# A change to a kernel

A Trainium2 kernel in Tile for eight cores. Each change is traced through the code before it is run; then its result is given, and at the end why.

## The inputs

From the reference program:

~~~python
D_MODEL = 2048
BATCH = 1
SEQ = 512
DEPTH = 1
GRID_W = 64
CTX_LEN = 256
N_MIXERS = 3
N_MOD = 6
EPS = 1e-6
NEG_INF = -1e30
D_FF = 5632
FFN_CONV = 3
CHUNK = 128
A_WIDTH = 2 * D_MODEL
A_GROUPS = 16
NA_HEADS = 16
NA_HEAD_DIM = D_MODEL // NA_HEADS
NA_KH_MAX = 8
NA_KW = 16
RNN_WIDTH = D_MODEL
RNN_HEADS = 16
RNN_HEAD_DIM = RNN_WIDTH // RNN_HEADS
RNN_CONV = 4
RG_C = 8.0
N_A_LAYERS = (DEPTH + N_MIXERS - 1) // N_MIXERS
N_B_LAYERS = (DEPTH + N_MIXERS - 2) // N_MIXERS
N_C_LAYERS = (DEPTH + N_MIXERS - 3) // N_MIXERS
kernel_name = 'hybrid_interleaved_diffusion_block'
_drawn_inputs = setup_float32
def setup_float32(seed: int = 0) -> dict:
    key = jax.random.key(0)
    ks = iter(jax.random.split(key, 32))
    def nrm(shape, scale):
        return jax.random.normal(next(ks), shape, jnp.float32) * scale
    D = D_MODEL
    nA, nB, nC = N_A_LAYERS, N_B_LAYERS, N_C_LAYERS
    a0 = jax.random.uniform(next(ks), (nC, 2, RNN_WIDTH), jnp.float32, 0.9, 0.999)
    s = a0 ** (1.0 / RG_C)
    c_lam = jnp.log(s) - jnp.log1p(-s)
    return {
        'x': nrm((BATCH, SEQ, D), 1.0),
        'c': nrm((BATCH, D), 1.0),
        'ctx': nrm((BATCH, CTX_LEN, D), 1.0),
        'c_ctx': nrm((D,), 1.0),
        'ada_w': nrm((DEPTH, D, N_MOD * D), D ** -0.5),
        'ada_b': nrm((DEPTH, N_MOD * D), 0.02),
        'norm_g': 1.0 + nrm((DEPTH, 2, D), 0.05),
        'ffn_w_up': nrm((DEPTH, D, 2 * D_FF), D ** -0.5),
        'ffn_conv_w': nrm((DEPTH, FFN_CONV, 2 * D_FF), FFN_CONV ** -0.5),
        'ffn_conv_b': nrm((DEPTH, 2 * D_FF), 0.02),
        'ffn_w_down': nrm((DEPTH, D_FF, D), D_FF ** -0.5),
        'a_w_in': nrm((nA, D, 2 * A_WIDTH), D ** -0.5),
        'a_g_v': 1.0 + nrm((nA, A_WIDTH), 0.05),
        'a_w_s': nrm((nA, A_GROUPS, CHUNK, CHUNK), CHUNK ** -0.5),
        'a_b_s': nrm((nA, A_GROUPS, CHUNK), 0.1),
        'a_w_out': nrm((nA, A_WIDTH, D), A_WIDTH ** -0.5),
        'b_w_qkv': nrm((nB, D, 3 * D), D ** -0.5),
        'b_rpb': nrm((nB, NA_HEADS, 2 * NA_KH_MAX - 1, 2 * NA_KW - 1), 0.2),
        'b_w_out': nrm((nB, D, D), D ** -0.5),
        'c_w_in': nrm((nC, D, 2 * RNN_WIDTH), D ** -0.5),
        'c_conv_w': nrm((nC, RNN_CONV, RNN_WIDTH), RNN_CONV ** -0.5),
        'c_conv_b': nrm((nC, RNN_WIDTH), 0.02),
        'c_w_gate': nrm((nC, 2, 2, RNN_HEADS, RNN_HEAD_DIM, RNN_HEAD_DIM), RNN_HEAD_DIM ** -0.5),
        'c_b_gate': nrm((nC, 2, 2, RNN_HEADS, RNN_HEAD_DIM), 0.1),
        'c_lam': c_lam,
        'c_w_out': nrm((nC, RNN_WIDTH, D), RNN_WIDTH ** -0.5),
        'final_g': 1.0 + nrm((D,), 0.05),
    }
def setup_float32(seed=0):
    import zlib
    import numpy as np
    out = dict(_drawn_inputs(seed))
    spreads = {}
    factors = {'ffn_conv_b': 5.166}
    for name, (base, spread) in spreads.items():
        noise = np.random.default_rng([zlib.crc32(name.encode()), seed]).standard_normal(out[name].shape)
        drawn = base * np.exp(spread * noise) if base else spread * noise
        out[name] = jnp.asarray(drawn.astype(out[name].dtype))
    for name, factor in factors.items():
        out[name] = (out[name] * factor).astype(out[name].dtype)
    return out
def setup_inputs():
    return {k: jnp.asarray(v).astype(jnp.bfloat16) for k, v in setup_float32(0).items()}
~~~

## The kernel

This version passes the check below.

~~~python
from concourse import mybir
import concourse.bass as bass
from concourse.masks import make_identity
BF = mybir.dt.bfloat16
F32 = mybir.dt.float32
AF = mybir.ActivationFunctionType
ALU = mybir.AluOpType
AX = mybir.AxisListType
ET = mybir.EngineType
C8 = ("core_a", "core_b", "hbm")
EPS = 1e-6
GROUP = [list(range(8))]
def input_shard_spec():
    return {
        "x": (None, None, C8),
        "norm_g": (None, None, C8),
        "ffn_w_down": (None, None, C8),
        "a_g_v": (None, C8),
        "a_w_s": (None, C8, None, None),
        "a_b_s": (None, C8, None),
        "a_w_out": (None, None, C8),
        "final_g": (C8,),
    }
def kernel(tc, ins, outs):
    nc = tc.nc
    order = {ET.PE, ET.SP, ET.Pool, ET.Activation, ET.DVE}
    with (
        tc.sbuf_pool(name="big", bufs=1) as big,
        tc.sbuf_pool(name="one", bufs=1) as one,
        tc.sbuf_pool(name="wk", bufs=2) as wk,
        tc.psum_pool(name="ps", bufs=6) as ps,
        tc.psum_pool(name="pm", bufs=2) as pm,
        tc.manual_schedule(engines=order),
    ):
        body(tc, nc, ins, outs, big, one, wk, ps, pm)
def body(tc, nc, ins, outs, big, one, wk, ps, pm):
    V, S, P, T = nc.vector, nc.scalar, nc.gpsimd, nc.tensor
    H0, U0, W0, O0, N0, T0 = 0, 50176, 95232, 129024, 145600, 161984
    n_all = big.tile([128, 8, 2, 512], BF, name="n_all", offset=H0)
    h_all = [
        [big.tile([128, 8, 2, 256], BF, name=f"h_all{h}{g}", offset=H0 + 16384 + 16384 * h + 8192 * g) for g in range(2)]
        for h in range(2)
    ]
    ada01 = big.tile([128, 16, 2, 256], BF, name="ada01", offset=U0)
    ada2 = big.tile([128, 16, 256], BF, name="ada2", offset=U0 + 16384)
    ada3 = big.tile([128, 16, 256], BF, name="ada3", offset=U0 + 24576)
    ada4 = big.tile([128, 16, 256], BF, name="ada4", offset=U0 + 32768)
    ada5 = big.tile([128, 16, 256], BF, name="ada5", offset=W0 + 25600)
    winv = big.tile([128, 16, 512], BF, name="winv", offset=W0)
    winu = big.tile([128, 16, 512], BF, name="winu", offset=W0 + 16384)
    wout = big.tile([128, 32, 256], BF, name="wout", offset=O0)
    n2_all = big.tile([128, 8, 2, 512], BF, name="n2_all", offset=N0)
    ident = one.tile([128, 128], BF, name="ident")
    make_identity(nc, ident[:])
    ones = one.tile([128, 128], BF, name="ones")
    V.memset(ones[:], 1.0)
    mhalf = one.tile([128, 4], F32, name="mhalf")
    V.memset(mhalf[:], -0.5)
    loads = []
    def after(i, j):
        tc.add_manual_dep(
            i.ins, j.ins.name,
            mybir.DependencyInfo(mybir.DependencyClass.Sync, mybir.DependencyReason.DATA),
            reason="pace loads",
        )
    def load(out, in_, depth=4):
        i = nc.sync.dma_start(out=out, in_=in_)
        if depth:
            if len(loads) >= depth:
                after(i, loads[-depth])
            loads.append(i)
        return i
    x_tok = one.tile([128, 4, 256], BF, name="x_tok")
    cT = one.tile([128, 16], BF, name="cT")
    rowsA = one.tile([9, 256], BF, name="rowsA")
    pid = nc.sync.partition_id()
    S.dma_start(out=x_tok[:], in_=ins["x"][0].rearrange("(t p) d -> p t d", p=128))
    warm = one.tile([128, 1], F32, name="warm")
    S.activation(out=warm[:], in_=ones[:, 0:1], func=AF.Tanh)
    S.dma_start(out=cT[:], in_=ins["c"][0].rearrange("(p j) -> p j", p=128))
    junk = big.tile([128, 256], BF, name="junk", offset=T0)
    junka = big.tile([128, 256], BF, name="junka", offset=T0 + 512)
    xs = one.tile([128, 4], F32, name="xs")
    for t in range(4):
        if t % 2:
            xsq = S.activation(out=junka[:], in_=x_tok[:, t], func=AF.Square, scale=2048.0**-0.5, accum_out=xs[:, t : t + 1])
        else:
            V.scalar_tensor_tensor(
                out=junk[:], in0=x_tok[:, t], scalar=1.0 / 2048.0, in1=x_tok[:, t],
                op0=ALU.mult, op1=ALU.mult, accum_out=xs[:, t : t + 1],
            )
    S.dma_start(out=rowsA[0:2, :], in_=ins["norm_g"][0])
    apid = nc.scalar.partition_id()
    S.dma_start(
        out=rowsA[2:8, :],
        in_=ins["ada_b"][0].rearrange("(m d) -> m d", m=6)[:, bass.ds(apid * 256, 256)],
    )
    ada = ins["ada_w"][0].rearrange("(p j) (m d) -> p j m d", p=128, m=6)
    for q in range(4):
        for m in range(2):
            i = load(
                ada01[:, 4 * q : 4 * q + 4, m, :], ada[:, 4 * q : 4 * q + 4, m, bass.ds(pid * 256, 256)],
                depth=4,
            )
            if q == 2 and m == 0:
                after(i, xsq)
    win = ins["a_w_in"][0].rearrange("(k p) c -> p k c", p=128)
    wv = []
    def load_winv(odd, q, depth):
        ks = slice(4 * q + odd, 4 * q + odd + 3, 2)
        wv.append(load(winv[:, ks, :], win[:, ks, bass.ds(pid * 512 + 4096, 512)], depth=depth))
    load_winv(0, 0, 4)
    load_winv(0, 1, 4)
    gate_b = {}
    def load_gate_bias(m):
        gate_b[m] = one.tile([128, 256], BF, name=f"gate_b{m}")
        load(
            gate_b[m][:],
            ins["ada_b"][0][bass.ds(pid * 256 + 2048 * m, 256)].unsqueeze(0).to_broadcast([128, 256]), depth=0,
        )
    load_gate_bias(2)
    ws_raw = one.tile([128, 2, 128], BF, name="ws_raw")
    load(ws_raw[:], ins["a_w_s"][0].rearrange("g p q -> p g q"), depth=0)
    gv_rows = one.tile([4, 128], BF, name="gv_rows")
    load(gv_rows[:], ins["a_g_v"][0].rearrange("(j p) -> j p", p=128), depth=0)
    bs_bc = one.tile([128, 2, 128], BF, name="bs_bc")
    bs_load = load(
        bs_bc[:],
        ins["a_b_s"][0].rearrange("g p -> (g p)").unsqueeze(0).to_broadcast([128, 256]).rearrange("c (g p) -> c g p", g=2),
        depth=0,
    )
    for odd, q, depth in ((0, 2, 1), (0, 3, 2), (1, 0, 2), (1, 1, 3), (1, 2, 3), (1, 3, 3)):
        load_winv(odd, q, depth)
    for q in range(8):
        load(winu[:, 2 * q : 2 * q + 2, :], win[:, 2 * q : 2 * q + 2, bass.ds(pid * 512, 512)])
    def load_ada(m, t, qs):
        for q in qs:
            load(t[:, 4 * q : 4 * q + 4, :], ada[:, 4 * q : 4 * q + 4, m, bass.ds(pid * 256, 256)])
    load_ada(2, ada2, range(4))
    load_ada(3, ada3, range(4))
    load_ada(4, ada4, range(2))
    wo = ins["a_w_out"][0].rearrange("(k p) d -> p k d", p=128)
    for q in range(8):
        load(wout[:, 4 * q : 4 * q + 4, :], wo[:, 4 * q : 4 * q + 4, :])
    load_ada(4, ada4, range(2, 4))
    tanh_c = one.tile([128, 16], F32, name="tanh_c")
    S.activation(out=tanh_c[:], in_=cT[:], func=AF.Tanh, scale=0.5)
    sc32 = one.tile([128, 16], F32, name="sc32")
    V.scalar_tensor_tensor(out=sc32[:], in0=tanh_c[:], scalar=1.0, in1=cT[:], op0=ALU.add, op1=ALU.mult)
    scf = one.tile([128, 16], F32, name="scf")
    V.tensor_scalar(out=scf[:], in0=sc32[:], scalar1=0.5, scalar2=None, op0=ALU.mult)
    sc = one.tile([128, 16], BF, name="sc")
    V.tensor_scalar(out=sc[:], in0=sc32[:], scalar1=0.5, scalar2=None, op0=ALU.mult)
    xs_all = one.tile([128, 8, 4], F32, name="xs_all")
    vs_all = [one.tile([128, 8, 2], F32, name=f"vs_all{h}") for h in range(2)]
    s2_all = [one.tile([128, 8, 1], F32, name=f"s2_all{t}") for t in range(4)]
    shared1 = [xs_all[:], n_all[:]] + [t[:] for t in vs_all]
    shared_b = [n2_all[:]] + [t[:] for p in h_all for t in p] + [t[:] for t in s2_all]
    def bcast(cc, sem, dst, src, pat, acq=None):
        n = cc.remote_dma_broadcast_einops(dst, src, remote_sem=sem, repeat=pat)
        cc.wait_inc(sem, n, acquire=[dst if acq is None else acq])
    def rstd(mean, width, name):
        r = one.tile([128, width], F32, name="r" + name)
        P.tensor_tensor(out=r[:], in0=mean, in1=mhalf[:, 0:width], op=ALU.pow)
        return r
    def mean_eps(parts, n):
        tot = wk.tile([128, 1], F32, name="tot", tag="tot")
        jr = wk.tile([128, n], F32, name="jr", tag=f"jr{n}")
        V.scalar_tensor_tensor(
            out=jr[:], in0=parts, scalar=EPS / n, in1=ones[:, 0:n], op0=ALU.add, op1=ALU.mult, accum_out=tot[:]
        )
        return tot
    def bigps(name):
        return ps.tile([128, 512], F32, name=name, tag="b")
    def smallps(name, dt=F32):
        return pm.tile([128, 512 if dt == F32 else 1024], dt, name=name, tag="m")
    with tc.collective(replica_groups=GROUP, shared_outs=shared1, sems=9) as cc:
        sem = iter(cc.sems)
        bcast(cc, next(sem), xs_all[:], xs[:], "R p f -> S p R f")
        xtot = one.tile([128, 4], F32, name="xtot")
        V.tensor_reduce(out=xtot[:], in_=xs_all[:].rearrange("p r t -> p t r"), axis=AX.X, op=ALU.add)
        V.tensor_scalar(out=xtot[:], in0=xtot[:], scalar1=EPS, scalar2=None, op0=ALU.add)
        rx = rstd(xtot[:], 4, "x")
        xn = big.tile([128, 4, 256], BF, name="xn", offset=T0 + 12288)
        for t in range(4):
            V.tensor_scalar(out=xn[:, t], in0=x_tok[:, t], scalar1=rx[:, t : t + 1], scalar2=None, op0=ALU.mult)
        mods = one.tile([128, 6, 2], F32, name="mods")
        def matvec(psum, t, ms, js):
            for j in js:
                for m in ms:
                    T.matmul(
                        psum[:, m : m + 1], lhsT=ada01[:, j, m, 128 * t : 128 * t + 128],
                        rhs=sc[:, j : j + 1], start=(j + m == 0), stop=(j == 15 and m == 1),
                    )
        def finish_mods(psum, m0, n):
            V.tensor_tensor(
                out=mods[:, m0 : m0 + n, :],
                in0=psum[:, 0 : 2 * n].rearrange("p (m t) -> p m t", t=2),
                in1=colA[:, :, 2 + m0 : 2 + m0 + n].rearrange("p t m -> p m t"),
                op=ALU.add,
            )
        mp = [smallps("mp0"), bigps("mp1")]
        for t in range(2):
            matvec(mp[t], t, range(2), range(0, 8))
        colp = smallps("colp", BF)
        for t in range(2):
            T.transpose(colp[:, 8 * t : 8 * t + 8], rowsA[0:8, 128 * t : 128 * t + 128], ident[0:8, 0:8])
        colA = one.tile([128, 2, 8], F32, name="colA")
        V.tensor_copy(colA[:], colp[:, 0:16].rearrange("p (t v) -> p t v", t=2))
        g1b = one.tile([128, 2], F32, name="g1b")
        V.scalar_tensor_tensor(out=g1b[:], in0=colA[:, :, 3], scalar=1.0, in1=colA[:, :, 0], op0=ALU.add, op1=ALU.mult)
        for t in range(2):
            matvec(mp[t], t, range(2), range(8, 12))
        xtp = []
        def x_transpose(d):
            tp = bigps(f"xtp{d}")
            tpb = tp[:].bitcast(BF)
            for t in range(4):
                T.transpose(tpb[:, 128 * t : 128 * t + 128], xn[:, t, 128 * d : 128 * d + 128], ident[:])
            xtp.append(tpb)
        x_transpose(0)
        vp = [bigps(f"vp{i}") for i in range(2)]
        def idle(n):
            x0 = x_tok[:, 0:2, :].rearrange("p t d -> p (t d)")
            T.matmul(vp[1][:, 0:n], lhsT=ones[:], rhs=x0[:, 0:n], start=True, stop=True)
        for t in range(2):
            matvec(mp[t], t, [0], range(12, 16))
        idle(384)
        for t in range(2):
            matvec(mp[t], t, [1], range(12, 16))
        x_transpose(1)
        for i in range(4):
            idle(512)
        vp += [bigps(f"vp{2 + i}") for i in range(2)]
        gs0 = one.tile([128, 2], F32, name="gs0")
        n_my = big.tile([128, 2, 512], BF, name="n_my", offset=T0 + 14336)
        def finish01(d):
            V.scalar_tensor_tensor(
                out=gs0[:, d : d + 1], in0=mp[d][:, 1:2], scalar=colA[:, d, 0:1], in1=g1b[:, d : d + 1],
                op0=ALU.mult, op1=ALU.add,
            )
            V.tensor_tensor(out=mods[:, 0, d : d + 1], in0=mp[d][:, 0:1], in1=colA[:, d, 2:3], op=ALU.add)
        finish01(0)
        for t in range(4):
            hs = slice(128 * t, 128 * t + 128)
            V.tensor_scalar(out=n_my[:, 0, hs], in0=xtp[0][:, hs], scalar1=gs0[:, 0:1], scalar2=mods[:, 0, 0:1], op0=ALU.mult, op1=ALU.add)
            bcast(cc, next(sem), n_all[:, :, 0, hs], n_my[:, 0, hs], "R p f -> S p R f")
        finish01(1)
        for h in range(2):
            hs = slice(256 * h, 256 * h + 256)
            ni = S.activation(out=n_my[:, 1, hs], in_=xtp[1][:, hs], func=AF.Identity, scale=gs0[:, 1:2], bias=mods[:, 0, 1:2])
            after(ni, wv[4] if h else bs_load)
            bcast(cc, next(sem), n_all[:, :, 1, hs], n_my[:, 1, hs], "R p f -> S p R f")
        conv_rows = big.tile([4, 1408], BF, name="conv_rows", offset=T0 + 13312)
        cw, cb = ins["ffn_conv_w"][0], ins["ffn_conv_b"]
        for c0, src, n in ((0, (pid * 704), 704), (704, (pid * 704 + 5632) + 640, 64), (768, (pid * 704 + 5632), 640)):
            load(conv_rows[0:3, c0 : c0 + n], cw[:, bass.ds(src, n)], depth=0)
            load(conv_rows[3:4, c0 : c0 + n], cb[:, bass.ds(src, n)], depth=0)
        part = {}
        todo = []
        def queue_mod(m, src, n=16):
            f = [one.tile([128, 256], F32, name=f"pf{i}", tag=f"pf{i}") for i in range(2)]
            o = [wk.tile([128, 256], BF, name=f"pb{m}{i}", tag=f"pb{i}") for i in range(2)]
            part[m] = o
            def step(j):
                i = j % 2
                dst = o[i] if j >= n - 2 else f[i]
                if j < 2:
                    V.tensor_scalar(out=dst[:], in0=src[:, j], scalar1=scf[:, j : j + 1], scalar2=None, op0=ALU.mult)
                else:
                    V.scalar_tensor_tensor(
                        out=dst[:], in0=src[:, j], scalar=scf[:, j : j + 1], in1=f[i][:], op0=ALU.mult, op1=ALU.add
                    )
            todo.extend([lambda j=j: step(j) for j in range(n)])
        def drain(n):
            for _ in range(min(n, len(todo))):
                todo.pop(0)()
        v_sb = big.tile([128, 4, 512], BF, name="v_sb", offset=T0)
        vss = [one.tile([128, 2], F32, name=f"vss{h}") for h in range(2)]
        junk5 = big.tile([128, 512], BF, name="junk5", offset=T0 + 12288)
        rv = []
        def v_mm(vp, t, kts):
            for kt in kts:
                T.matmul(
                    vp[:], lhsT=n_all[:, kt // 2, kt % 2, 128 * t : 128 * t + 128],
                    rhs=winv[:, kt, :], start=(kt == 0), stop=(kt == 15),
                )
        def v_out(h, vp, steps=0):
            for i in range(2):
                t = 2 * h + i
                S.activation(out=v_sb[:, t], in_=vp[i][:], func=AF.Gelu_apprx_tanh)
                V.scalar_tensor_tensor(
                    out=junk5[:], in0=v_sb[:, t], scalar=1.0 / 4096.0, in1=v_sb[:, t],
                    op0=ALU.mult, op1=ALU.mult, accum_out=vss[h][:, i : i + 1],
                )
                if i == 0:
                    drain(steps)
            bcast(cc, next(sem), vs_all[h][:], vss[h][:], "R p f -> S p R f")
        evens, odds = range(0, 16, 2), range(1, 16, 2)
        for n in (slice(0, 4), slice(4, 6), slice(6, 8)):
            for t in range(4):
                v_mm(vp[t], t, evens[n])
        for kt in odds:
            for t in range(2):
                v_mm(vp[t], t, [kt])
        v_out(0, vp[0:2])
        v_mm(vp[2], 2, odds)
        gvp = smallps("gvp", BF)
        T.transpose(gvp[:, 0:4], gv_rows[:], ident[0:4, 0:4])
        for g in range(2):
            T.transpose(gvp[:, 128 + 128 * g : 256 + 128 * g], ws_raw[:, g], ident[:])
        gvc = one.tile([128, 4], F32, name="gvc")
        V.tensor_copy(gvc[:], gvp[:, 0:4])
        wsT = one.tile([128, 2, 128], BF, name="wsT")
        V.tensor_copy(wsT[:], gvp[:, 128:384].rearrange("p (g q) -> p g q", g=2))
        v_mm(vp[3], 3, odds)
        def v_rstd(h, steps=0):
            vt = one.tile([128, 2], F32, name=f"vt{h}")
            V.tensor_reduce(out=vt[:], in_=vs_all[h][:].rearrange("p r t -> p t r"), axis=AX.X, op=ALU.add)
            V.tensor_scalar(out=vt[:], in0=vt[:], scalar1=EPS, scalar2=None, op0=ALU.add)
            r = rstd(vt[:], 2, f"v{h}")
            drain(steps)
            w = big.tile([128, 2, 2, 128], BF, name=f"wsr{h}", offset=T0 + 16384 + 1024 * h)
            for i in range(2):
                for g in range(2):
                    V.tensor_scalar(out=w[:, i, g], in0=wsT[:, g], scalar1=r[:, i : i + 1], scalar2=None, op0=ALU.mult)
            return w
        w0 = v_rstd(0)
        queue_mod(2, ada2)
        v_out(1, vp[2:4], 4)
    with tc.collective(replica_groups=GROUP, shared_outs=shared_b, sems=12) as cc:
        sem = iter(cc.sems)
        u_sb = big.tile([128, 4, 512], BF, name="u_sb", offset=T0 + 4096)
        h_my = big.tile([128, 4, 512], BF, name="h_my", offset=T0 + 8192)
        def u_mm(h, jp):
            hs = slice(256 * h, 256 * h + 256)
            up = bigps(f"up{h}{jp}")
            for jj in range(2):
                j = 2 * jp + jj
                for kt in range(16):
                    T.matmul(
                        up[:, 256 * jj : 256 * jj + 256],
                        lhsT=winu[:, kt, 128 * j : 128 * j + 128],
                        rhs=n_all[:, kt // 2, kt % 2, hs], start=(kt == 0), stop=(kt == 15),
                    )
            S.activation(
                out=u_sb[:, 2 * jp : 2 * jp + 2, hs], in_=up[:].rearrange("p (j f) -> p j f", j=2),
                func=AF.Gelu_apprx_tanh,
            )
        def mix(h, g, w):
            mx = bigps(f"mx{h}{g}")
            st = wk.tile([128, 2, 256], BF, name="st", tag=f"st{g}")
            for jj in range(2):
                j = 2 * g + jj
                for i in range(2):
                    T.matmul(
                        mx[:, 256 * jj + 128 * i : 256 * jj + 128 * i + 128],
                        lhsT=v_sb[:, 2 * h + i, 128 * j : 128 * j + 128],
                        rhs=w[:, i, g], start=True, stop=True,
                    )
            for jj in range(2):
                j = 2 * g + jj
                V.scalar_tensor_tensor(
                    out=st[:, jj].rearrange("p (n q) -> p n q", n=2),
                    in0=mx[:, 256 * jj : 256 * jj + 256].rearrange("p (n q) -> p n q", n=2),
                    scalar=gvc[:, j : j + 1],
                    in1=bs_bc[:, g, :].unsqueeze(1).to_broadcast([128, 2, 128]),
                    op0=ALU.mult, op1=ALU.add,
                )
            return st
        def h_out(h, g, st):
            hs = slice(256 * h, 256 * h + 256)
            js = slice(2 * g, 2 * g + 2)
            V.tensor_tensor(out=h_my[:, js, hs], in0=st[:], in1=u_sb[:, js, hs], op=ALU.mult)
            if h + g < 2:
                h_send(h, g)
        def h_send(h, g):
            hs = slice(256 * h, 256 * h + 256)
            js = slice(2 * g, 2 * g + 2)
            bcast(cc, next(sem), h_all[h][g][:], h_my[:, js, hs], "R p j f -> S p R j f")
        def gate_row(m, dt):
            bp = smallps(f"gp{m}")
            for i in range(2):
                T.matmul(bp[:, 0:256], lhsT=ones[:], rhs=part[m][i][:], start=(i == 0), stop=(i == 1))
            bc = one.tile([128, 256], dt, name=f"gate{m}")
            V.tensor_tensor(out=bc[:], in0=bp[:, 0:256], in1=gate_b[m][:], op=ALU.add)
            return bc
        for g in range(2):
            u_mm(0, g)
            if g == 0:
                drain(3)
                st = [mix(0, 0, w0)]
                h_out(0, 0, st[0])
                st.append(mix(0, 1, w0))
                w1 = v_rstd(1, 2)
                drain(4)
            else:
                h_out(0, 1, st[1])
                queue_mod(3, ada3)
                drain(8)
        st = [mix(1, g, w1) for g in range(2)]
        drain(9)
        u_mm(1, 0)
        h_out(1, 0, st[0])
        queue_mod(4, ada4, 14)
        drain(7)
        u_mm(1, 1)
        h_out(1, 1, st[1])
        gate2 = gate_row(2, F32)
        drain(1)
        wupA = big.tile([128, 16, 2, 320], BF, name="wupA", offset=U0)
        wupB = big.tile([128, 16, 2, 384], BF, name="wupB", offset=U0 + 20480)
        wdn = big.tile([128, 44, 256], BF, name="wdn", offset=W0)
        wup = ins["ffn_w_up"][0].rearrange("(k p) c -> p k c", p=128)
        gcol, vcol = pid * 704, pid * 704 + 5632
        def load_a(q, i):
            ks = slice(4 * q, 4 * q + 4)
            load(wupA[:, ks, i, :], wup[:, ks, bass.ds((gcol, vcol)[i] + 384, 320)], depth=3)
        load_a(0, 0)
        load_a(1, 0)
        x2 = one.tile([128, 4, 256], F32, name="x2")
        ss2 = one.tile([128, 4], F32, name="ss2")
        x2n = big.tile([128, 4, 256], BF, name="x2n", offset=T0)
        n2_my = big.tile([128, 2, 512], BF, name="n2_my", offset=T0 + 2048)
        yps = {}
        b_order = [(jp, r, jj) for rs in (range(7), (7,)) for jp in range(2) for r in rs for jj in range(2)]
        def b_mm(t, lo, hi):
            if t not in yps:
                yps[t] = bigps(f"yp{t}")
            for n in range(lo, hi):
                jp, r, jj = b_order[n] if t < 2 else (n // 16, (n // 2) % 8, n % 2)
                T.matmul(
                    yps[t][:, 0:256], lhsT=h_all[t // 2][jp][:, r, jj, 128 * (t % 2) : 128 * (t % 2) + 128],
                    rhs=wout[:, 4 * r + 2 * jp + jj, :], start=(n == 0), stop=(n == 31),
                )
        last_sq = [None]
        def b_sum(t):
            tmp = wk.tile([128, 256], F32, name="ytmp", tag="ytmp")
            V.tensor_tensor(out=tmp[:], in0=yps[t][:, 0:256], in1=gate2[:], op=ALU.mult)
            V.tensor_tensor(out=x2[:, t], in0=tmp[:], in1=x_tok[:, t], op=ALU.add)
            junkf = wk.tile([128, 256], F32, name="jf", tag="jf")
            last_sq[0] = S.activation(out=junkf[:], in_=x2[:, t], func=AF.Square, scale=2048.0**-0.5, accum_out=ss2[:, t : t + 1])
            bcast(cc, next(sem), s2_all[t][:], ss2[:, t : t + 1], "R p f -> S p R f")
        def load_behind(t, *pieces):
            for k, (q, i) in enumerate(pieces):
                load_a(q, i)
                if k == 0:
                    after(loads[-1], last_sq[0])
        def b_norm(t, steps=0):
            tot = mean_eps(s2_all[t][:, :, 0], 8)
            r2 = rstd(tot[:], 1, f"t{t}")
            drain(steps)
            V.tensor_scalar(out=x2n[:, t], in0=x2[:, t], scalar1=r2[:], scalar2=None, op0=ALU.mult)
        def b_transpose(t):
            ts = slice(128 * t, 128 * t + 128)
            tp = smallps(f"x2tp{t}", BF)
            for d in range(2):
                T.transpose(tp[:, 128 * d : 128 * d + 128], x2n[:, t, 128 * d : 128 * d + 128], ident[:])
            S.activation(out=n2_my[:, 0, ts], in_=tp[:, 0:128], func=AF.Identity, scale=gs2[:, 0:1], bias=mods[:, 3, 0:1])
            V.tensor_scalar(out=n2_my[:, 1, ts], in0=tp[:, 128:256], scalar1=gs2[:, 1:2], scalar2=mods[:, 3, 1:2], op0=ALU.mult, op1=ALU.add)
            bcast(cc, next(sem), n2_all[:, :, :, ts], n2_my[:, :, ts], "R p d f -> S p R d f")
        cwc = one.tile([128, 11, 4], F32, name="cwc")
        b_mm(0, 0, 32)
        b_sum(0)
        drain(len(todo) - 2)
        h_send(1, 1)
        load_behind(0, (2, 0))
        b_norm(0, 2)
        for t in range(1, 4):
            b_mm(t, 0 if t == 1 else 6, 32)
            b_sum(t)
            if t == 1:
                load_behind(1, (3, 0), (0, 1))
            if t == 2:
                load_behind(2, (1, 1), (2, 1), (3, 1))
                for q in range(4):
                    load(ada5[:, 4 * q : 4 * q + 4, :], ada[:, 4 * q : 4 * q + 4, 5, bass.ds(pid * 256, 256)], depth=2)
                for q in range(8):
                    ks = slice(2 * q, 2 * q + 2)
                    for i, c0 in enumerate((gcol, vcol)):
                        load(wupB[:, ks, i, :], wup[:, ks, bass.ds(c0, 384)], depth=2 if q < 2 else 4)
                load_gate_bias(5)
                fg_bc = one.tile([128, 256], BF, name="fg_bc")
                load(fg_bc[:], ins["final_g"][:].unsqueeze(0).to_broadcast([128, 256]), depth=0)
                wd = ins["ffn_w_down"][0].rearrange("(r c) d -> c r d", r=8)
                load(wdn[0:64, 0:4, :], wd[640:704].rearrange("c (m b) d -> b c m d", b=2)[0])
                load(wdn[64:128, 0:4, :], wd[640:704].rearrange("c (m b) d -> b c m d", b=2)[1])
                for i in (3, 4, 0, 1, 2):
                    for q in range(2):
                        load(wdn[:, 4 + 8 * i + 4 * q : 8 + 8 * i + 4 * q, :], wd[128 * i : 128 * i + 128, 4 * q : 4 * q + 4])
            if t < 3:
                b_mm(t + 1, 0, 6)
                if t == 1:
                    mp34 = smallps("mp34")
                    for k in range(4):
                        for i in range(2):
                            T.matmul(
                                mp34[:, k : k + 1], lhsT=part[3 + k // 2][i][:, 128 * (k % 2) : 128 * (k % 2) + 128],
                                rhs=ones[:, 0:1], start=(i == 0), stop=(i == 1 and k < 2),
                            )
                        for j in (14, 15) if k >= 2 else ():
                            T.matmul(
                                mp34[:, k : k + 1], lhsT=ada4[:, j, 128 * (k - 2) : 128 * (k - 2) + 128],
                                rhs=sc[:, j : j + 1], start=False, stop=(j == 15),
                            )
                    finish_mods(mp34, 3, 2)
                    gs2 = one.tile([128, 2], F32, name="gs2")
                    V.scalar_tensor_tensor(out=gs2[:], in0=mods[:, 4, :], scalar=1.0, in1=colA[:, :, 1], op0=ALU.add, op1=ALU.mult)
                b_transpose(t - 1)
                b_norm(t)
        cwp = smallps("cwp", BF)
        for i in range(11):
            T.transpose(cwp[:, 4 * i : 4 * i + 4], conv_rows[:, 128 * i : 128 * i + 128], ident[0:4, 0:4])
        V.tensor_copy(cwc[:], cwp[:, 0:44].rearrange("p (i v) -> p i v", v=4))
        def up_w(name, kt):
            if name == "mx":
                return wmx[:, kt, :]
            s_, i = int(name[0] == "v"), int(name[1])
            if i >= 3:
                return wupA[:, kt, s_, 128 * (i - 3) : 128 * (i - 3) + 128]
            return wupB[:, kt, s_, 128 * i : 128 * i + 128]
        par = {n: i for i, n in enumerate(["g0", "g1", "g2", "g3", "g4", "mx", "v0", "v1", "v2", "v3", "v4"])}
        zp = {}
        def up_mm(name, cs, kts=range(16)):
            if name not in zp:
                zp[name] = bigps("z" + name)
            for kt in kts:
                T.matmul(
                    zp[name][:, cs], lhsT=up_w(name, kt), rhs=n2_all[:, kt // 2, kt % 2, cs],
                    start=(kt == 0), stop=(kt == 15),
                )
        up_mm("g3", slice(0, 128))
        b_transpose(2)
        b_norm(3)
        up_mm("g3", slice(128, 256))
        up_mm("g4", slice(0, 256))
        b_transpose(3)
        wmx = big.tile([128, 16, 128], BF, name="wmx", offset=T0 + 14336)
        V.tensor_copy(wmx[:].rearrange("p k (s c) -> p k s c", s=2), wupA[:, :, :, 256:320])
        for nme in ("v3", "v4", "mx"):
            up_mm(nme, slice(0, 256))
        queue_mod(5, ada5)
        drain(16)
    h2_all = [big.tile([128, 8, 512], BF, name=f"h2_all{i}", offset=H0 + 8192 * i) for i in range(5)]
    mix_all = big.tile([128, 9, 512], BF, name="mix_all", offset=H0 + 40960)
    fin_all = [big.tile([128, 8, 129], F32, name=f"fin_all{t}", offset=O0 + 4128 * t) for t in range(3)]
    fin_h = big.tile([128, 8, 130], F32, name="fin_h", offset=O0 + 12384)
    fin_l = big.tile([128, 130], F32, name="fin_l", offset=T0 + 16416)
    shared2 = [t[:] for t in h2_all] + [mix_all[:]] + [t[:] for t in fin_all] + [fin_h[:]]
    with tc.collective(replica_groups=GROUP, shared_outs=shared2, sems=12) as cc:
        sem = iter(cc.sems)
        cvn = [0]
        def conv(name):
            z, i = zp[name], par[name]
            k = cvn[0] % 4
            cvn[0] += 1
            t = big.tile([128, 512], F32, name="cv" + name, offset=T0 + 2048 * k)
            S.activation(out=t[:], in_=z[:], func=AF.Identity, scale=cwc[:, i, 1:2], bias=cwc[:, i, 3:4])
            V.scalar_tensor_tensor(out=t[:, 1:512], in0=z[:, 0:511], scalar=cwc[:, i, 0:1], in1=t[:, 1:512], op0=ALU.mult, op1=ALU.add)
            V.scalar_tensor_tensor(out=t[:, 0:511], in0=z[:, 1:512], scalar=cwc[:, i, 2:3], in1=t[:, 0:511], op0=ALU.mult, op1=ALU.add)
            return t
        def finish_mixed():
            t = conv("mx")
            sg = wk.tile([64, 512], BF, name="sgm", tag="sg")
            S.activation(out=sg[:], in_=t[0:64, :], func=AF.Silu)
            vm = wk.tile([64, 512], BF, name="vm", tag="st1")
            S.activation(out=vm[:], in_=t[64:128, :], func=AF.Copy)
            hm = big.tile([64, 512], BF, name="h2m", offset=T0 + 8192)
            V.tensor_tensor(out=hm[:], in0=sg[:], in1=vm[:], op=ALU.mult)
            bcast(cc, next(sem), mix_all[0:64, 1:9, :], hm[:], "R p f -> S p R f")
            bcast(cc, next(sem), mix_all[64:128, 0:8, :], hm[:], "R p f -> S p R f")
        def finish_g(i):
            t = conv(f"g{i}")
            sg = wk.tile([128, 512], BF, name=f"sg{i}", tag="sg")
            S.activation(out=sg[:], in_=t[:], func=AF.Silu)
            return sg
        def finish_v(i, sg):
            t = conv(f"v{i}")
            hm = big.tile([128, 512], BF, name=f"h2_{i}", offset=T0 + 9216 + 1024 * i)
            V.tensor_tensor(out=hm[:], in0=sg[:], in1=t[:], op=ALU.mult)
            bcast(cc, next(sem), h2_all[i][:], hm[:], "R p f -> S p R f")
        h1 = slice(256, 512)
        sgs = {}
        for i in (3, 4):
            up_mm(f"g{i}", h1)
            sgs[i] = finish_g(i)
            up_mm(f"v{i}", h1)
            finish_v(i, sgs[i])
        up_mm("mx", h1)
        finish_mixed()
        gate5 = gate_row(5, BF)
        x2hl = wk.tile([128, 2, 256], BF, name="x2hl", tag="ytmp")
        S.copy(out=x2hl[:, 0], in_=x2[:, 3])
        V.tensor_tensor(out=x2hl[:, 1], in0=x2[:, 3], in1=x2hl[:, 0], op=ALU.subtract)
        def scale_wdn(lo, hi):
            V.tensor_tensor(
                out=wdn[:, lo:hi], in0=wdn[:, lo:hi],
                in1=gate5[:].unsqueeze(1).to_broadcast([128, hi - lo, 256]), op=ALU.mult,
            )
        chunks = [(28, 32), (32, 36), (36, 40), (40, 44), (0, 4), (4, 8), (8, 12), (12, 16), (16, 20), (20, 24), (24, 28)]
        for i in range(3):
            up_mm(f"g{i}", slice(0, 512))
            sgs[i] = finish_g(i)
            up_mm(f"v{i}", slice(0, 512))
            if i == 2:
                for ch in chunks[8:]:
                    scale_wdn(*ch)
            finish_v(i, sgs[i])
            if i < 2:
                for ch in chunks[4 * i : 4 * i + 4]:
                    scale_wdn(*ch)
        dps = {}
        def d_mm(t, pieces, cs=slice(0, 256)):
            key = (t, cs.start)
            if key not in dps:
                dps[key] = bigps(f"dp{t}_{cs.start}")
            o = dps[key][:, 0 : cs.stop - cs.start]
            ts = slice(128 * t, 128 * t + 128)
            if t == 3:
                for i in range(2):
                    T.matmul(o, lhsT=ident[:], rhs=x2hl[:, i, cs], start=(i == 0), stop=False)
            for pc in pieces:
                for r in range(8 if pc >= 0 else 4):
                    if pc < 0:
                        l, k = mix_all[:, 2 * r + 1, ts], r
                    else:
                        l, k = h2_all[pc][:, r, ts], 4 + 8 * pc + r
                    T.matmul(o, lhsT=l, rhs=wdn[:, k, cs], start=(t < 3 and pc == 3 and r == 0), stop=(pc == 2 and r == 7))
            return o
        fin_my = big.tile([128, 3, 129], F32, name="fin_my", offset=T0 + 14336)
        def d_out(o, msg, dst, x2t):
            x3 = wk.tile([128, 256], F32, name="x3", tag="st0")
            V.tensor_tensor(out=x3[:], in0=o, in1=x2t, op=ALU.add)
            jf = wk.tile([128, 256], F32, name="jf", tag="jf")
            S.activation(out=jf[:], in_=x3[:], func=AF.Square, scale=2048.0**-0.5, accum_out=msg[:, 128:129])
            V.tensor_tensor(out=msg[:, 0:128].bitcast(BF), in0=x3[:], in1=fg_bc[:], op=ALU.mult)
            bcast(cc, next(sem), dst, msg, "R p f -> S p R f")
        split = 192
        def d_out_first(o):
            jf = wk.tile([128, split], F32, name="jf", tag="jf")
            S.activation(out=jf[:], in_=o, func=AF.Square, scale=2048.0**-0.5, accum_out=fin_l[:, 0:1])
            V.tensor_tensor(out=fin_l[:, 1 : 1 + split // 2].bitcast(BF), in0=o, in1=fg_bc[:, 0:split], op=ALU.mult)
            cs = slice(0, 1 + split // 2)
            bcast(cc, next(sem), fin_h[:, :, cs], fin_l[:, cs], "R p f -> S p R f")
        def d_out_last(o):
            jf = wk.tile([128, 256 - split], F32, name="jf", tag="jf")
            S.activation(out=jf[:], in_=o, func=AF.Square, scale=2048.0**-0.5, accum_out=fin_l[:, 129:130])
            i = V.tensor_tensor(out=fin_l[:, 1 + split // 2 : 129].bitcast(BF), in0=o, in1=fg_bc[:, split:256], op=ALU.mult)
            cs = slice(1 + split // 2, 130)
            bcast(cc, next(sem), fin_h[:, :, cs], fin_l[:, cs], "R p f -> S p R f")
            return i
        def rstd_act(mean, name):
            r = one.tile([128, 1], F32, name="r" + name)
            S.activation(out=r[:], in_=mean, func=AF.Abs_reciprocal_sqrt)
            return r
        def store_last():
            tot = mean_eps(fin_h[:, :, 0:130:129], 16)
            r3 = rstd_act(tot[:], "f3")
            o = big.tile([128, 8, 256], BF, name="o3", offset=T0 + 4096)
            rows = outs[0][0, 384:512, :].rearrange("p (r d) -> p r d", r=8)
            src = fin_h[:, :, 1:129]
            for lo, hi, on_act in ((0, 2, False), (2, 6, False), (6, 8, True)):
                hs = slice(lo, hi)
                if on_act:
                    S.activation(out=o[:, hs], in_=src[:, hs].bitcast(BF), func=AF.Copy, scale=r3[:])
                else:
                    V.tensor_scalar(out=o[:, hs], in0=src[:, hs].bitcast(BF), scalar1=r3[:], scalar2=None, op0=ALU.mult)
                q = S if on_act else nc.sync
                q.dma_start(out=rows[:, hs], in_=o[:, hs])
        def scaled(t, on_act):
            f = fin_all[t]
            tot = mean_eps(f[:, :, 128], 8)
            r3 = rstd_act(tot[:], f"f{t}")
            o = big.tile([128, 8, 256], BF, name=f"o{t}", offset=T0 + 4096 * (t % 2))
            V.tensor_scalar(out=o[:, 0:4], in0=f[:, 0:4, 0:128].bitcast(BF), scalar1=r3[:], scalar2=None, op0=ALU.mult)
            if on_act:
                S.activation(out=o[:, 4:8], in_=f[:, 4:8, 0:128].bitcast(BF), func=AF.Copy, scale=r3[:])
            else:
                V.tensor_scalar(out=o[:, 4:8], in0=f[:, 4:8, 0:128].bitcast(BF), scalar1=r3[:], scalar2=None, op0=ALU.mult)
            return o
        def store(t, o, queue, behind=None):
            rows = outs[0][0, 128 * t : 128 * t + 128, :].rearrange("p (r d) -> p r d", r=8)
            for h, q in enumerate((nc.sync, queue)):
                i = q.dma_start(out=rows[:, 4 * h : 4 * h + 4], in_=o[:, 4 * h : 4 * h + 4])
                if behind is not None:
                    after(i, behind)
        early, full = [3, 4, -1, 0, 1], [3, 4, -1, 0, 1, 2]
        d_mm(0, early)
        d_mm(1, early)
        for t in range(2):
            d_out(d_mm(t, [2]), fin_my[:, t, :], fin_all[t][:], x2[:, t])
        for t in range(2):
            store(t, scaled(t, True), S)
        d_out(d_mm(2, full), fin_my[:, 2, :], fin_all[2][:], x2[:, 2])
        d_out_first(d_mm(3, full, slice(0, split)))
        o2 = scaled(2, False)
        last = d_out_last(d_mm(3, full, slice(split, 256)))
        store(2, o2, nc.sync, last)
        store_last()
~~~

## The check

Each version is built for the chip and then run in the instruction-level simulator with its race detector on. The run must end, and the outputs must be finite and agree with the reference within bounds. A version can fail by a data race, a semaphore race, a deadlock, NaN or inf, wrong values, a read of memory that it has not written, or a refusal by the build. The simulator fills memory that was never written with NaN and refuses most reads of bytes that still belong to an earlier tile. Tile gives a tile its slot at its first write; tiles of one tag take their slots in the order in which the code first writes them, while other ready work may be reordered; a deadlock over slots is found when the kernel is built.

## Change 1, to the kernel above

~~~diff
--- before.py
+++ after.py
@@ -251,26 +251,36 @@
             ni = S.activation(out=n_my[:, 1, hs], in_=xtp[1][:, hs], func=AF.Identity, scale=gs0[:, 1:2], bias=mods[:, 0, 1:2])
             after(ni, wv[4] if h else bs_load)
             bcast(cc, next(sem), n_all[:, :, 1, hs], n_my[:, 1, hs], "R p f -> S p R f")
-        conv_rows = big.tile([4, 1408], BF, name="conv_rows", offset=T0 + 13312)
+        conv_rows = big.tile([44, 128], BF, name="conv_rows", offset=T0 + 13312)
         cw, cb = ins["ffn_conv_w"][0], ins["ffn_conv_b"]
-        for c0, src, n in ((0, (pid * 704), 704), (704, (pid * 704 + 5632) + 640, 64), (768, (pid * 704 + 5632), 640)):
-            load(conv_rows[0:3, c0 : c0 + n], cw[:, bass.ds(src, n)], depth=0)
-            load(conv_rows[3:4, c0 : c0 + n], cb[:, bass.ds(src, n)], depth=0)
+        rows4 = conv_rows[:].rearrange("(v i) c -> v i c", v=4)
+        for src, vs in ((cw, slice(0, 3)), (cb, slice(3, 4))):
+            for base, i0, half in ((0, 0, 0), (5632, 6, 64)):
+                load(
+                    rows4[vs, i0 : i0 + 5, :],
+                    src[:, bass.ds(pid * 704 + base, 640)].rearrange("v (i c) -> v i c", c=128), depth=0,
+                )
+                load(
+                    rows4[vs, 5:6, half : half + 64],
+                    src[:, bass.ds(pid * 704 + (base + 640), 64)].unsqueeze(1), depth=0,
+                )
         part = {}
         todo = []
-        def queue_mod(m, src, n=16):
-            f = [one.tile([128, 256], F32, name=f"pf{i}", tag=f"pf{i}") for i in range(2)]
+        def queue_mod(m, src, n=16, merge=False):
+            f = [one.tile([128, 256], F32, name=f"pf{i}", tag=f"pf{m % 2}{i}") for i in range(2)]
             o = [wk.tile([128, 256], BF, name=f"pb{m}{i}", tag=f"pb{i}") for i in range(2)]
-            part[m] = o
+            part[m] = o[0:1] if merge else o
             def step(j):
                 i = j % 2
-                dst = o[i] if j >= n - 2 else f[i]
+                dst = o[i] if j >= n - 2 and not merge else f[i]
                 if j < 2:
                     V.tensor_scalar(out=dst[:], in0=src[:, j], scalar1=scf[:, j : j + 1], scalar2=None, op0=ALU.mult)
                 else:
                     V.scalar_tensor_tensor(
                         out=dst[:], in0=src[:, j], scalar=scf[:, j : j + 1], in1=f[i][:], op0=ALU.mult, op1=ALU.add
                     )
+                if merge and j == n - 1:
+                    P.tensor_tensor(out=o[0][:], in0=f[0][:], in1=f[1][:], op=ALU.add)
             todo.extend([lambda j=j: step(j) for j in range(n)])
         def drain(n):
             for _ in range(min(n, len(todo))):
@@ -326,7 +336,7 @@
                     V.tensor_scalar(out=w[:, i, g], in0=wsT[:, g], scalar1=r[:, i : i + 1], scalar2=None, op0=ALU.mult)
             return w
         w0 = v_rstd(0)
-        queue_mod(2, ada2)
+        queue_mod(2, ada2, merge=True)
         v_out(1, vp[2:4], 4)
     with tc.collective(replica_groups=GROUP, shared_outs=shared_b, sems=12) as cc:
         sem = iter(cc.sems)
@@ -380,8 +390,7 @@
             bcast(cc, next(sem), h_all[h][g][:], h_my[:, js, hs], "R p j f -> S p R j f")
         def gate_row(m, dt):
             bp = smallps(f"gp{m}")
-            for i in range(2):
-                T.matmul(bp[:, 0:256], lhsT=ones[:], rhs=part[m][i][:], start=(i == 0), stop=(i == 1))
+            T.matmul(bp[:, 0:256], lhsT=ones[:], rhs=part[m][0][:], start=True, stop=True)
             bc = one.tile([128, 256], dt, name=f"gate{m}")
             V.tensor_tensor(out=bc[:], in0=bp[:, 0:256], in1=gate_b[m][:], op=ALU.add)
             return bc
@@ -459,7 +468,7 @@
             S.activation(out=n2_my[:, 0, ts], in_=tp[:, 0:128], func=AF.Identity, scale=gs2[:, 0:1], bias=mods[:, 3, 0:1])
             V.tensor_scalar(out=n2_my[:, 1, ts], in0=tp[:, 128:256], scalar1=gs2[:, 1:2], scalar2=mods[:, 3, 1:2], op0=ALU.mult, op1=ALU.add)
             bcast(cc, next(sem), n2_all[:, :, :, ts], n2_my[:, :, ts], "R p d f -> S p R d f")
-        cwc = one.tile([128, 11, 4], F32, name="cwc")
+        cwc = one.tile([128, 4, 11], F32, name="cwc")
         b_mm(0, 0, 32)
         b_sum(0)
         drain(len(todo) - 2)
@@ -509,9 +518,8 @@
                 b_transpose(t - 1)
                 b_norm(t)
         cwp = smallps("cwp", BF)
-        for i in range(11):
-            T.transpose(cwp[:, 4 * i : 4 * i + 4], conv_rows[:, 128 * i : 128 * i + 128], ident[0:4, 0:4])
-        V.tensor_copy(cwc[:], cwp[:, 0:44].rearrange("p (i v) -> p i v", v=4))
+        T.transpose(cwp[:, 0:44], conv_rows[:], ident[0:44, 0:44])
+        V.tensor_copy(cwc[:], cwp[:, 0:44].rearrange("p (v i) -> p v i", v=4))
         def up_w(name, kt):
             if name == "mx":
                 return wmx[:, kt, :]
@@ -539,7 +547,7 @@
         V.tensor_copy(wmx[:].rearrange("p k (s c) -> p k s c", s=2), wupA[:, :, :, 256:320])
         for nme in ("v3", "v4", "mx"):
             up_mm(nme, slice(0, 256))
-        queue_mod(5, ada5)
+        queue_mod(5, ada5, merge=True)
         drain(16)
     h2_all = [big.tile([128, 8, 512], BF, name=f"h2_all{i}", offset=H0 + 8192 * i) for i in range(5)]
     mix_all = big.tile([128, 9, 512], BF, name="mix_all", offset=H0 + 40960)
@@ -549,15 +557,16 @@
     shared2 = [t[:] for t in h2_all] + [mix_all[:]] + [t[:] for t in fin_all] + [fin_h[:]]
     with tc.collective(replica_groups=GROUP, shared_outs=shared2, sems=12) as cc:
         sem = iter(cc.sems)
+        split = 192
         cvn = [0]
         def conv(name):
             z, i = zp[name], par[name]
             k = cvn[0] % 4
             cvn[0] += 1
             t = big.tile([128, 512], F32, name="cv" + name, offset=T0 + 2048 * k)
-            S.activation(out=t[:], in_=z[:], func=AF.Identity, scale=cwc[:, i, 1:2], bias=cwc[:, i, 3:4])
-            V.scalar_tensor_tensor(out=t[:, 1:512], in0=z[:, 0:511], scalar=cwc[:, i, 0:1], in1=t[:, 1:512], op0=ALU.mult, op1=ALU.add)
-            V.scalar_tensor_tensor(out=t[:, 0:511], in0=z[:, 1:512], scalar=cwc[:, i, 2:3], in1=t[:, 0:511], op0=ALU.mult, op1=ALU.add)
+            S.activation(out=t[:], in_=z[:], func=AF.Identity, scale=cwc[:, 1, i : i + 1], bias=cwc[:, 3, i : i + 1])
+            V.scalar_tensor_tensor(out=t[:, 1:512], in0=z[:, 0:511], scalar=cwc[:, 0, i : i + 1], in1=t[:, 1:512], op0=ALU.mult, op1=ALU.add)
+            V.scalar_tensor_tensor(out=t[:, 0:511], in0=z[:, 1:512], scalar=cwc[:, 2, i : i + 1], in1=t[:, 0:511], op0=ALU.mult, op1=ALU.add)
             return t
         def finish_mixed():
             t = conv("mx")
@@ -589,9 +598,9 @@
         up_mm("mx", h1)
         finish_mixed()
         gate5 = gate_row(5, BF)
-        x2hl = wk.tile([128, 2, 256], BF, name="x2hl", tag="ytmp")
-        S.copy(out=x2hl[:, 0], in_=x2[:, 3])
-        V.tensor_tensor(out=x2hl[:, 1], in0=x2[:, 3], in1=x2hl[:, 0], op=ALU.subtract)
+        x2hl = wk.tile([128, 2, 256 - split], BF, name="x2hl", tag="ytmp")
+        S.copy(out=x2hl[:, 0], in_=x2[:, 3, split:256])
+        V.tensor_tensor(out=x2hl[:, 1], in0=x2[:, 3, split:256], in1=x2hl[:, 0], op=ALU.subtract)
         def scale_wdn(lo, hi):
             V.tensor_tensor(
                 out=wdn[:, lo:hi], in0=wdn[:, lo:hi],
@@ -616,16 +625,16 @@
                 dps[key] = bigps(f"dp{t}_{cs.start}")
             o = dps[key][:, 0 : cs.stop - cs.start]
             ts = slice(128 * t, 128 * t + 128)
-            if t == 3:
+            if cs.start:
                 for i in range(2):
-                    T.matmul(o, lhsT=ident[:], rhs=x2hl[:, i, cs], start=(i == 0), stop=False)
+                    T.matmul(o, lhsT=ident[:], rhs=x2hl[:, i], start=(i == 0), stop=False)
             for pc in pieces:
                 for r in range(8 if pc >= 0 else 4):
                     if pc < 0:
                         l, k = mix_all[:, 2 * r + 1, ts], r
                     else:
                         l, k = h2_all[pc][:, r, ts], 4 + 8 * pc + r
-                    T.matmul(o, lhsT=l, rhs=wdn[:, k, cs], start=(t < 3 and pc == 3 and r == 0), stop=(pc == 2 and r == 7))
+                    T.matmul(o, lhsT=l, rhs=wdn[:, k, cs], start=(not cs.start and pc == 3 and r == 0), stop=(pc == 2 and r == 7))
             return o
         fin_my = big.tile([128, 3, 129], F32, name="fin_my", offset=T0 + 14336)
         def d_out(o, msg, dst, x2t):
@@ -635,11 +644,12 @@
             S.activation(out=jf[:], in_=x3[:], func=AF.Square, scale=2048.0**-0.5, accum_out=msg[:, 128:129])
             V.tensor_tensor(out=msg[:, 0:128].bitcast(BF), in0=x3[:], in1=fg_bc[:], op=ALU.mult)
             bcast(cc, next(sem), dst, msg, "R p f -> S p R f")
-        split = 192
         def d_out_first(o):
+            x3 = wk.tile([128, split], F32, name="x3", tag="st0")
+            V.tensor_tensor(out=x3[:], in0=o, in1=x2[:, 3, 0:split], op=ALU.add)
             jf = wk.tile([128, split], F32, name="jf", tag="jf")
-            S.activation(out=jf[:], in_=o, func=AF.Square, scale=2048.0**-0.5, accum_out=fin_l[:, 0:1])
-            V.tensor_tensor(out=fin_l[:, 1 : 1 + split // 2].bitcast(BF), in0=o, in1=fg_bc[:, 0:split], op=ALU.mult)
+            S.activation(out=jf[:], in_=x3[:], func=AF.Square, scale=2048.0**-0.5, accum_out=fin_l[:, 0:1])
+            V.tensor_tensor(out=fin_l[:, 1 : 1 + split // 2].bitcast(BF), in0=x3[:], in1=fg_bc[:, 0:split], op=ALU.mult)
             cs = slice(0, 1 + split // 2)
             bcast(cc, next(sem), fin_h[:, :, cs], fin_l[:, cs], "R p f -> S p R f")
         def d_out_last(o):
~~~

### Trace

1. The diff, hunk by hunk.
- `conv_rows` becomes [44, 128] at T0 + 13312, viewed as `rows4` (v i) c, and is filled by eight DMAs instead of six.
- `queue_mod` gets tags `pf{m % 2}{i}` and a `merge` mode with a GpSimd add into `o[0]`.
- `queue_mod(2)` and `queue_mod(5)` use `merge=True`, and `gate_row` does one matmul.
- `cwc` becomes [128, 4, 11], produced by one transpose of 44 rows and a copy, and `conv` indexes it as [v, i].
- `split` moves up. `x2hl` shrinks to 64 columns in tag `ytmp`.
- `d_mm` seeds with `x2hl` only when `cs.start` is nonzero, and the start flag follows.
- `d_out_first` adds `x2[:, 3, 0:split]` through an `x3` tile in tag `st0`.

2. Which bytes does `conv_rows` cover? It takes 256 bytes per partition, T0+13312 to T0+13568, on 44 partitions. `xn` covers T0+12288 to T0+14336 and is last read by `x_transpose(1)`, which the code places earlier. The overlap is therefore a tile handover that Tile tracks. `junk5` ends at T0+13312, `h_my` at T0+12288, `n_my` begins at T0+14336, and so does `wmx`. `h2_4` starts at T0+13312, but it is written after the transpose that reads `conv_rows`. No live tile shares these bytes.

3. Are all 44 rows written by the logical pattern? The row is 11v + i. For `cw`, vs = 0:3. Base 0 writes i = 0..4 from columns 0..639, and base 5632 with i0 = 6 writes i = 6..10. The mixed row i = 5 gets columns 0..63 from pid·704 + 640 and columns 64..127 from pid·704 + 5632 + 640. `cb` does the same for v = 3. Row count is 3·11 + 11 = 44, each full. The old layout put gate tiles at 0..4, the mixed tile at 5 and value tiles at 6..10, and `par` still gives mx = 5 and v0 = 6. Shapes match: [3,5,128] to [3,5,128], and [3,1,64] against `unsqueeze(1)`.

4. Is the destination addressed as written? `rows4[0:3, 0:5, :]` has partition step 11 in dim 0 and one whole partition in dim 1. The Trainium skill's DMA page says that an SBUF-side pattern whose non-leading dim steps whole partitions builds and runs, but on the chip lands inside the dim-0 partition's row. By that rule v = 0 would put 1280 bytes in partition 0, and rows 1..4 would stay unwritten. The page also exempts a destination walked through a DGE shape register, while the printed lines show only a register in the source offset. The page describes silicon. The check is a build and a simulator run, and the page says such a pattern builds. Under flat `partition * row + element` indexing, step 3 holds exactly. Whether the simulator copies the chip here is not settled by the printed lines, so this remains the main risk.

5. Transpose and use. `cwp[:, 0:44]` is bf16 and receives [44,128] transposed with `ident[0:44, 0:44]`. The output is contiguous, even in count and at the bank start, so the two-byte transpose rule on the PSUM page is met. Column 11v + i is split as (v i) into `cwc[:, v, i]`. `conv` reads v = 1 as the centre tap, v = 3 as bias, and 0 and 2 as side taps. These match the old indices. Each scalar is [128,1] F32.

6. The merge, run by hand for m = 2. j = 0 and 1 write f[0] and f[1]. j = 8 reads and writes f[0]. j = 14 writes f[0], j = 15 writes f[1], and then `P.tensor_tensor` adds them into `o[0]`. All three operands are in SBUF, which GpSimd may access. The vector-to-GpSimd dependency is a tile dependency, so Tile gives it a semaphore. `part[2]` is `o[0:1]`, and `gate_row` reads `[0]` alone. `o[1]` is never written, so it takes no slot, and nobody reads it. Modulations 3 and 4 keep both halves, as `mp34` reads them.

7. Can the slots deadlock? Counts: m = 2 drains 4, 3, 2, 4 and then 3 of the 8. m = 3 starts in the same drain, in pf1x, and finishes later. m = 4 then reuses pf0x, after m = 2's GpSimd add in code order. `o[0]` for m = 4 is the third pb0 tile and is first written at j = 12, in `b_norm(0, 2)`. Its slot's earlier reader is `gate_row(2)`, already issued. m = 5 reuses pf1x after m = 3 and takes m = 3's pb0 slot after `mp34`. No cycle appears.

8. Space, because two extra 1024-byte F32 buffers arrive. `big` ends at 161984 + 18432 = 180416. The `one` pool, with 32-byte rounding, sums to about 17856, including 4096 for pf, 4096 for x2, 2048 for x_tok and 192 for cwc. `wk` is two times 6272 (pb 1024, st 2048, ytmp, jf and sg 1024 each, small ones 128), or 12544. The total is 210816, against about 208 KiB. It fits with about 2,000 bytes left.

9. The final residual. For t = 3 and columns 0:192, `cs.start` is 0, so no seed is added and the first matmul (pc = 3, r = 0) has start=True. The middle pieces add, and pc = 2, r = 7 stops. `d_out_first` then adds `x2[:, 3, 0:192]`, so the residual enters once. For 192:256 the first `x2hl` matmul starts, the second adds, and `not cs.start` is False, so nothing resets it. `x2hl[:, i]` is 64 wide, equal to `o`. For t = 0..2 `cs.start` is 0 and `d_out` adds x2, as before. The two t = 3 groups have separate PSUM tiles and keys.

10. `x3` in `d_out_first` has one PSUM input and one SBUF input, which VectorE allows. It takes 768 bytes in the 1024-byte `st0` slot. It is the fourth x3 over two slots, and earlier readers are already issued. `fin_l` columns 0 and 1..96 are written before the broadcast, as its `cs` requires. `split` is defined before `x2hl` and every closure that uses it.

11. Numerics: the merged gate rounds once to bf16 instead of twice, and the 192 columns take the residual in F32. Neither loosens the result. The broadcasts are unchanged in number, so `sems=12` in each later collective is still enough.

12. Weighing: arithmetic, slots, space and accumulation flags all close. The riskiest new access is the partition-stepping destination `rows4[vs, i0 : i0 + 5, :]`. The row map in step 3 closes it under flat indexing. Chip-style addressing in the simulator would leave rows unwritten for the transpose. The forecast is a pass, with that one reservation.

Verdict before the run: it passes the check (chance of passing: 66 in 100).

### Result

The version read memory that it had not written, or went out of bounds.

~~~text
concourse.bass_interp.WorkerFailure: Worker process crashed during simulation: 1 (exit code 1), 2 (exit code 1), 3 (exit code 1), 4 (exit code 1), 5 (exit code 1), 6 (exit code 1), 7 (exit code 1), 8 (exit code 1)
Worker 1 raised ValueError: conv_rows_353: access pattern [[1408, 3], [1, 640]] at element offset 0, with 2-byte elements, spans bytes [0, 1280) of each partition, counted from the tensor's first byte there, but the tensor's bytes there are [0, 256). On trn2 a run past the end does not wrap into the next partition: it lands on whatever is allocated after the tensor in the same one. Keep the access inside the tensor, or allocate one tensor that covers the whole range
(The other workers' errors are in this exception's `raised`, and on stderr.)
~~~

## Trying a fix

Step 4 names this fault. `[[1408, 3], [1, 640]]` is `rows4[0:3, 0:5, :]`: five 128-element rows folded into one run per dim-0 entry, bytes [0, 1280) against [0, 256). A repair has to walk consecutive rows through dim 0, so each `v` needs its own DMA.

~~~diff
--- before.py
+++ after.py
@@ -254,14 +254,14 @@
         conv_rows = big.tile([44, 128], BF, name="conv_rows", offset=T0 + 13312)
         cw, cb = ins["ffn_conv_w"][0], ins["ffn_conv_b"]
-        rows4 = conv_rows[:].rearrange("(v i) c -> v i c", v=4)
-        for src, vs in ((cw, slice(0, 3)), (cb, slice(3, 4))):
+        for v in range(4):
+            src = cw[v] if v < 3 else cb[0]
             for base, i0, half in ((0, 0, 0), (5632, 6, 64)):
                 load(
-                    rows4[vs, i0 : i0 + 5, :],
-                    src[:, bass.ds(pid * 704 + base, 640)].rearrange("v (i c) -> v i c", c=128), depth=0,
+                    conv_rows[11 * v + i0 : 11 * v + i0 + 5, :],
+                    src[bass.ds(pid * 704 + base, 640)].rearrange("(i c) -> i c", c=128), depth=0,
                 )
                 load(
-                    rows4[vs, 5:6, half : half + 64],
-                    src[:, bass.ds(pid * 704 + (base + 640), 64)].unsqueeze(1), depth=0,
+                    conv_rows[11 * v + 5 : 11 * v + 6, half : half + 64],
+                    src[bass.ds(pid * 704 + (base + 640), 64)].unsqueeze(0), depth=0,
                 )
         part = {}
~~~

Each destination is now five whole rows or half of one row, at most 256 bytes in a partition, and dim 0 steps one partition. All 44 rows keep the order that `cwc` expects. The DMAs rise from eight to sixteen on the sync queue, while tile sizes and collective counts stay as they were. The main risk is a fault in the merge or residual hunks that the crash hid; their slots and accumulation flags close on paper. Chance of passing: 86 in 100.

The patched version passed the check.

The run confirms that the row loads were the refused access and that the rest of change 1 passes with them mended; the patched version was not run on a chip. The patch cures the fault and gives up only the grouping of the `cw` loads, eight DMAs becoming sixteen. "Each `v` needs its own DMA" is stricter than the rule: it follows only for five-row loads that keep this row order, in which the rows of three `v` are not one even walk through dim 0. Splitting by `v` is also not enough by itself, since the `cb` loads already took one `v` each and still stepped rows in dim 1; the plain slice `conv_rows[11 * v + i0 : 11 * v + i0 + 5, :]` puts those rows in dim 0. Whether the half-row loads, 128 bytes in a partition, needed splitting was not tested.

## Why change 1 failed

The rule that decides is in the message and on the Trainium skill's DMA page: an SBUF-side DMA pattern takes its partition from dim 0 alone, and later steps stay in that partition's row. Before the change, `conv_rows` was [4, 1408], each `v` was one partition, and each load was a plain column slice inside its row.

A chip would be harmed too: by that page the part of each five-row run past the first 256 bytes would land in unrelated bytes after the tile's row, and rows 1 to 4 and 7 to 10 of each group of 11 would not get their values.

The trace in hindsight. Step 4 had the fault and let it go. It computed the 1280 bytes and the unwritten rows, then wrote "the page says such a pattern builds" and left open whether the simulator follows the chip. 1280 bytes against a 256-byte row, with a stated rule against the pattern, was enough to forecast a failure. The shape-register exemption concerns a destination walked that way; here `pid` stands only in the source offset.

Step 3 checked the row map only under flat indexing, which is not how a DMA addresses SBUF. The map itself was sound: the patched version fills the same 44 rows in the same order and passes.

Step 7 holds: m = 2 queues 16 steps, drained 4, 3, 2, 4 and then the last 3 from `drain(8)`. It leaves out pb1, whose sequence differs from pb0's because `o[1]` of m = 2 is never written: m = 4's `o[1]` is the second pb1 tile first written, with no reuse before it. The conclusion of no cycle stands, and the patched version keeps the merge. Step 12's "The forecast is a pass" should have followed the page's rule.

To carry over. When a change views an SBUF tile with its partition dim split, as in "(v i) c -> v i c", and uses it as a DMA side, compare the bytes that the dims after dim 0 span, counted from the start offset in the partition, with one partition's row. If they run past it, the access is out of bounds, save for a destination walked through a DGE shape register.
